# A change to a kernel

A Trainium2 kernel in raw Bass. Each change is traced through the code before it is run; then its result is given, and at the end why.

## The inputs

From the reference program:

~~~python
D_MODEL = 1024
BATCH = 1
SEQ = 128
DEPTH = 2
DEC_BATCH = 1
DEC_SEQ = 512
PAST_LEN = 128
GRID_W = 64
N_HEADS = 8
N_KV = 2
HEAD_DIM = 64
GQA = N_HEADS // N_KV
WINDOW = 128
BLOCK = 128
ATT_SCALE = HEAD_DIM ** -0.5
ROPE_BASE = 10000.0
ROPE_PAIRS = HEAD_DIM // 4
DN_HEADS = 4
DK = 128
DV = 128
DN_CONV = 5
CHUNK = 64
N_DIR = 2
ATT_Q = N_HEADS * HEAD_DIM
ATT_KV = N_KV * HEAD_DIM
DN_QK = DN_HEADS * DK
DN_V = DN_HEADS * DV
DN_CONV_CH = 2 * DN_QK + DN_V
MIX_WIDTH = ATT_Q + DN_V
IN_DIM = ATT_Q + 2 * ATT_KV + DN_CONV_CH + DN_V + 2 * N_DIR * DN_HEADS
SPLIT_POINTS = (ATT_Q, ATT_Q + ATT_KV, ATT_Q + 2 * ATT_KV, ATT_Q + 2 * ATT_KV + DN_CONV_CH,
                ATT_Q + 2 * ATT_KV + DN_CONV_CH + DN_V,
                ATT_Q + 2 * ATT_KV + DN_CONV_CH + DN_V + N_DIR * DN_HEADS)
N_EXPERTS = 16
N_GROUPS = 4
EXPERTS_PER_GROUP = N_EXPERTS // N_GROUPS
TOP_K = 2
D_FF = 512
EPS = 1e-6
kernel_name = "hybrid_swa_gdn_grouped_moe_diffusion_step"
~~~

The reference program's inputs, by name, type and shape:

~~~text
x_prompt: float32 [1, 128, 1024]
x_sample: float32 [1, 512, 1024]
cache_k: float32 [1, 2, 128, 2, 64]
cache_v: float32 [1, 2, 128, 2, 64]
state_dn: float32 [1, 2, 2, 4, 128, 128]
c: float32 [1, 1024]
c_ctx: float32 [1024]
w_ada: float32 [2, 1024, 6144]
b_ada: float32 [2, 6144]
norm_attn: float32 [2, 1024]
norm_ffn: float32 [2, 1024]
w_in: float32 [2, 1024, 2832]
conv_w: float32 [2, 5, 1536]
a_log: float32 [2, 2, 4]
dt_bias: float32 [2, 2, 4]
q_norm: float32 [2, 64]
k_norm: float32 [2, 64]
sink: float32 [2, 8]
o_norm: float32 [2, 128]
w_out: float32 [2, 1024, 1024]
router_w: float32 [1024, 16]
router_bias: float32 [16]
w_gate: float32 [2, 16, 1024, 512]
w_up: float32 [2, 16, 1024, 512]
w_down: float32 [2, 16, 512, 1024]
~~~

## The kernel

This version passes the check below. Parts that the changes do not touch are left out, as marked.

~~~python
from contextlib import ExitStack
import concourse.bass as bass
from concourse import mybir
import math
import numpy as np
ALU = mybir.AluOpType
ACT = mybir.ActivationFunctionType
AX = mybir.AxisListType
F32 = mybir.dt.float32
I32 = mybir.dt.int32
F32R = mybir.dt.float32r
P = 128
# ... lines 13 to 19 stand in the diff
GRID_W = 64
NH, NKV, HD = 8, 2, 64
GQA = NH // NKV
NDIR, DH, DK = 2, 4, 128
# ... lines 24 to 26 left out
ATT_Q, ATT_KV = NH * HD, NKV * HD
# ... lines 28 to 32 left out
NE, NG, EPG = 16, 4, 4
FF = 512
KF = FF // P
EPS = 1e-6
ATT_SCALE = HD ** -0.5
ROPE_BASE, PAIRS = 10000.0, HD // 4
HB = 64
LEVELS = [2, 4, 8, 16, 32]
BF16 = mybir.dt.bfloat16
PIECES, PIECE = 6, 2048
MAXC = 2 * T // P + NE - 1
ZERO = 256
BIG = 1e30
# ... lines 46 to 77 left out
    at, cols, out = 0, {}, []
# ... lines 79 to 83 left out
    return cols, np.ascontiguousarray(np.concatenate(out, axis=1))
# ... lines 85 to 92 left out
class Phase:
    def __init__(self, nc, ctx, name, l=0):
        self.nc, self.ctx, self.name, self.l, self.sems, self.soft = nc, ctx, name, l, [], []
    def sb(self, name, shape, dt=F32):
        return self.ctx.enter_context(self.nc.sbuf_tensor(f"{self.name}_{name}_{self.l}", shape, dt))
    def sem(self, name):
        s = self.ctx.enter_context(self.nc.semaphore(f"{self.name}_{name}_{self.l}"))
        self.sems.append(s)
        return s
# ... lines 102 to 105 left out
    def close(self):
        if self.soft:
            self.nc.gpsimd.dma_reset()
        for run in runs(s.num for s in self.sems):
            self.nc.gpsimd.sem_clear(run)
        self.nc.all_engine_barrier()
class Chain:
    def __init__(self, eng, sem):
        self.eng, self.sem, self.n = eng, sem, 0
    def link(self, ins):
        self.n += 1
        ins.then_inc(self.sem, 1)
        self.eng.wait_ge(self.sem, self.n)
def col(ap, n=P):
    return ap.unsqueeze(2).to_broadcast([ap.shape[0], ap.shape[1], n])
def row(ap, m):
# ... lines 122 to 254 stand in the diff
        src = A.w_in[l:l + 1].rearrange("a (k p) n -> p (a k) n", p=P)
        eng.dma_start(G.first_view, src[:, :, Q0:Q0 + 512]).then_inc(G.q_in, 16)
    if rows:
        for n, dst in enumerate(G.mod_view):
            eng.dma_start(dst, A.mod_rows[l][:, n * D:(n + 1) * D].partition_broadcast(P)).then_inc(G.mod_in, 16)
def x_stats(ph, G, l, act, junk, ready):
    sq, lns = ph.sem("x_sq_done"), ph.sem("x_ln_done")
    for t in range(NT):
        ready(t)
        if t:
            act.wait_ge(sq, t)
        act.activation(junk, G.x[:, t, :], ACT.Square, accum_out=G.rstd[:, l, t:t + 1]).then_inc(sq, 1)
    act.wait_ge(sq, NT)
    act.activation(G.rstd[:, l, :], G.rstd[:, l, :], ACT.Ln, bias=G.eps[:, :], scale=1.0 / D).then_inc(lns, 1)
    act.wait_ge(lns, 1)
    return act.activation(G.rstd[:, l, :], G.rstd[:, l, :], ACT.Exp, scale=-0.5)
class Adaln:
    def __init__(self, ph, G, A, l, which, hi_of, lo_of, rows, junk):
        self.ph, self.G, self.A, self.l, self.which, self.hi_of, self.lo_of = ph, G, A, l, which, hi_of, lo_of
# ... lines 274 to 284 stand in the diff
            act.activation(self.hi_of(t, half), self.turned_half(t, half), ACT.Copy).then_inc(self.act_took, 1)
    def turned_half(self, t, half):
        return self.G.ps[:, 2 * (t % 2) + half, :].rearrange("p (k n) -> p k n", k=4)
# ... lines 288 to 295 stand in the diff
        dve.scalar_tensor_tensor(out=self.rows[:, b, :], in0=G.x[:, t, :], scalar=self.rstd[:, t:t + 1],
                                 in1=self.scale[:, c, :], op0=ALU.mult, op1=ALU.mult).then_inc(self.scaled, 1)
        dve.wait_ge(self.scaled, t + 1)
        dve.tensor_tensor(self.rows[:, b, :], self.rows[:, b, :], self.shift[:, c, :], ALU.add).then_inc(self.h_ready, 1)
# ... lines 300 to 318 left out
def projection_phase(nc, l, A, G, M):
    QKH = NH + NKV
    NQK = 2 * DH
    with ExitStack() as ctx:
        ph = Phase(nc, ctx, "projection", l)
        h_hi = ph.sb("hT_hi", [P, KD, T], F32R)
        KH = KD // 2
        flat = lambda a: a[:, :, :].rearrange("p a b -> p (a b)")
# ... lines 327 to 334 left out
        at = [0]
# ... lines 336 to 338 left out
        ring, raw, cvs, gain = carve(RS, KD, 512), carve(RC, LINE), carve(RC, OUTL), carve(QKH, HD)
        kctx, cwr = carve(ATT_KV), carve(P)[0:NCONV * CT, :]
        spare = M.kv[:, NT * DNV:2 * NT * DNV]
        ada = Adaln(ph, G, A, l, 0, hi_of, lo_of, spare[:, 0:2 * D].rearrange("p (a n) -> p a n", a=2), flat(cvs)[:, 0:D])
        cwT = ph.sb("cwT", [P, NCONV * CT])
        ss, rs = ph.sb("qk_ss", [P, NT, QKH]), ph.sb("qk_rs", [P, NT, QKH])
# ... lines 345 to 355 left out
        loaded = [ph.sem(f"in_loaded{i}") for i in range(RS)]
# ... lines 357 to 359 left out
        s_ = {n: ph.sem(n) for n in names}
# ... lines 361 to 373 left out
        BC = 136
# ... lines 375 to 381 left out
        blocks = [(QG, slice(P * b, P * (b + 1))) for b in range(4)] + [(KVG, slice(BC * b, BC * (b + 1))) for b in range(2)]
        QB, KVB = 4, 2
# ... lines 384 to 386 left out
        def raw_block(n, of=ring):
            g, cols = blocks[n]
            return of[:, g % RS, :, cols]
        def high_block(n):
            g, cols = blocks[n]
            return c_hi[:, (n - CB0) % 2] if CB0 <= n < ZB0 else high_of(g)[:, :, cols]
        def low_block(dve, n):
            dve.wait_ge(s_["w_hi"], n + 1)
            dve.tensor_tensor(raw_block(n, ring_r), raw_block(n), high_block(n).bitcast(F32), ALU.subtract).then_inc(s_["w_lo"], 1)
        with nc.Block() as block:
# ... lines 397 to 404 stand in the diff
                    if g == KVG:
                        sp.wait_ge(ada.h_ready, NT)
# ... lines 407 to 427 left out
            def _(pool):
                pool.memset(raw[:, :, :], 0.0).then_inc(s_["pads"], 1)
# ... lines 430 to 518 left out
            def _(act):
# ... lines 520 to 545 left out
                def high(n):
                    g = blocks[n][0]
                    act.wait_ge(*((G.q_in, 16 * (l + 1)) if g == QG else (loaded[g % RS], landed[g])))
                    if CB0 + 2 <= n < ZB0:
                        act.wait_ge(s_["chan"], n - CB0 - 1)
# ... lines 551 to 561 stand in the diff
                        ada.act_take(act, t + 1)
# ... lines 563 to 628 left out
            def _(dve):
# ... lines 630 to 674 left out
# ... lines 675 to 689 stand in the diff
                        for n in range(QB, CB0):
                            low_block(dve, n)
# ... lines 692 to 739 left out
                for t in range(NT):
# ... lines 741 to 746 stand in the diff
    PER = GQA
    assert PAIRN == PER * NT
    with ExitStack() as ctx:
        ph = Phase(nc, ctx, "mixer", l)
# ... lines 751 to 766 left out
        names = ("chain par_in s_in s_zero yf_zero s_out r_p g_p kq_p x0_p t1_p xx_p yy_p t1l_p yl_p ks_p xz_p qs_p qku_p ds_p "
                 "e_done b_done bl_done n1_done nt_done y0_done qk_done x0_done t1_done x_done y_done yf_done t1l_done yo_done "
# ... lines 769 to 774 stand in the diff
# ... lines 775 to 785 left out
        flat = lambda a: a.rearrange("p h n -> p (h n)")
        half = lambda b: slice(HB * b, HB * (b + 1))
        bank = lambda b: G.ps[:, b, :].rearrange("p (h n) -> p h n", h=DH)
        blocks = lambda b, c=0: G.ps[:, b, 256 * c:256 * (c + 1)].rearrange("p (h n) -> p h n", h=DH)
        with nc.Block() as block:
            @block.sync
            def _(sp):
# ... lines 793 to 807 stand in the diff
                    return pool.tensor_tensor(NTb[:, slot, d], Bt[:, d], row(G.c(f"level{level}_{d}"), DH), ALU.mult)
# ... lines 809 to 835 left out
            def _(pe):
# ... lines 837 to 864 left out
                def values(n):
# ... lines 866 to 869 left out
                    for i, x in enumerate(run):
                        for kv in range(NKV):
                            v = (vctx[:, half(kv)] if x == NT else
                                 G.qkv[:, x, ATT_Q + ATT_KV + kv * HD:ATT_Q + ATT_KV + (kv + 1) * HD])
                            mm = pe.matmul(G.ps[half(kv), 6, 0:P], v, pT[:, kv, i * P:(i + 1) * P],
                                           start=(i == 0), stop=(i == len(run) - 1))
                    mm.then_inc(s_["pv_p"], 1)
                def next_scores(n):
# ... lines 878 to 883 stand in the diff
                    mm.then_inc(s_[sem], 1)
                def eight(b, c, lhsT, rhs, sem):
# ... lines 886 to 974 left out
            def _(act):
# ... lines 976 to 983 left out
                def take(n):
# ... lines 985 to 990 stand in the diff
                        act.wait_ge(s_["r_p"], at(s, d))
                        for h in range(DH):
                            ins = act.activation(E[:, d, h, :], G.ps[:, d, h * P:(h + 1) * P], ACT.Exp,
                                                 bias=M.bias[:, d, tt[d], h:h + 1])
# ... lines 995 to 1026 left out
            def _(dve):
# ... lines 1028 to 1032 left out
                def stats(n):
# ... lines 1034 to 1043 left out
                                                     op0=ALU.mult, op1=ALU.min))
# ... lines 1045 to 1050 stand in the diff
                    for kv in range(NKV):
                        ins = dve.tensor_scalar(pr[:, kv, 0:nk], pr[:, kv, 0:nk], rden[:, kv:kv + 1], None, ALU.mult)
# ... lines 1053 to 1128 left out
def tail_phase(nc, l, A, G, M, R):
    with ExitStack() as ctx:
# ... lines 1131 to 1137 stand in the diff
        mT, hT = G.qkvT[:, 0:DH, 0:T], G.qkvT[:, DH:DH + KD, 0:T]
        def pool_of(buffer):
            flat, at = buffer, [0]
            def take(*shape):
                at[0] += math.prod(shape)
                view = flat[:, at[0] - math.prod(shape):at[0]]
                if len(shape) == 1:
                    return view
                names = "abcd"[:len(shape)]
                return view.rearrange(f"p ({' '.join(names)}) -> p {' '.join(names)}", **dict(zip(names, shape)))
# ... lines 1148 to 1150 left out
        of_qkv = pool_of(G.qkv[:, :, :].rearrange("p t n -> p (t n)"))
# ... lines 1152 to 1159 stand in the diff
        mrow, mcol = of_k(P)[0:4 * KD, :], of_k(4 * KD)
        lg, sc = of_q(NT, NE), of_q(NT, NE)
        bi, slot, tmp2 = (of_k(NT, NE) for _ in range(3))
# ... lines 1163 to 1167 left out
        ge = ph.sb("ge", [P, 2 * NT, MAXC + 1])
# ... lines 1169 to 1179 stand in the diff
        s_ = {n: ph.sem(n) for n in names}
        with nc.Block() as block:
            @block.sync
            def _(sp):
# ... lines 1184 to 1197 left out
# ... lines 1198 to 1206 stand in the diff
                    sp.dma_start(R.raw[:, j, :], piece_of(A, l, 0, j)).then_inc(s_["raw_in"], 16)
# ... lines 1208 to 1215 stand in the diff
                pool.tensor_tensor(rows[:, b, :], rows[:, b, :], rstd[:, t:t + 1].to_broadcast([P, D]), ALU.mult).then_inc(s_["scaled"], 1)
                pool.wait_ge(s_["scaled"], NT + 1)
                pool.tensor_tensor(rows[:, b, :], rows[:, b, :], shift[:, 1, :], ALU.add).then_inc(s_["h_ready"], 1)
            @block.tensor
            def _(pe):
# ... lines 1221 to 1243 left out
                def logits(t, h):
                    pe.wait_ge(s_["x_took"], 2 * t + h + 1)
                    out = G.ps[:, BM, 0:NE] if t == NT - 1 else G.ps[:, BL, t * NE:(t + 1) * NE]
                    for k in range(4 * h, 4 * h + 4):
# ... lines 1248 to 1256 stand in the diff
                pe.transpose(G.ps[:, BL, 0:4 * KD], mrow[:, :], G.c("ident")[0:4 * KD, 0:4 * KD]).then_inc(s_["mrow_p"], 1)
# ... lines 1258 to 1268 left out
                for r in range(NR):
# ... lines 1270 to 1281 left out
                        pe.wait_ge(s_["rwc_done"], 1)
# ... lines 1283 to 1289 stand in the diff
                pe.wait_ge(s_["sel_ready"], 1)
                for t in range(NT):
                    mm = pe.matmul(G.ps[0:NE, BX + 1, 0:1], sel[:, t, :], G.onesb[:, 0:1], start=(t == 0), stop=(t == NT - 1))
                mm.then_inc(s_["cnt_p"], 1)
                for t in range(NT):
                    for u in range(t + 1):
# ... lines 1296 to 1306 stand in the diff
                                   start=(i == 0), stop=(i == 2 * NT - 1))
                mm.then_inc(s_["idx_p"], 1)
            @block.scalar
            def _(act):
# ... lines 1311 to 1319 left out
                def store(t):
                    act.wait_ge(s_["h_ready"], t + 1)
                    act.dma_start(A.h_table[t * P:(t + 1) * P, :], rows[:, t % 3, :]).then_inc(s_[f"h_out{t % 3}"], 16)
                act.activation(sqb, M.o[:, :, :], ACT.Square).then_inc(s_["sq_done"], 1)
                act.wait_ge(s_["ss_done"], 1)
                act.activation(rs[:, :, :], ss[:, :, :], ACT.Ln).then_inc(s_["ln_done"], 1)
                act.wait_ge(s_["ln_done"], 1)
# ... lines 1327 to 1334 stand in the diff
                    if h == 0 and t + 1 < NT:
# ... lines 1336 to 1350 left out
                act.activation(warm[:, 1:2], G.eps[:, :], ACT.Sigmoid)
# ... lines 1352 to 1361 stand in the diff
            def _(dve):
# ... lines 1363 to 1420 left out
                for r in range(NR):
# ... lines 1422 to 1427 left out
                    if h == 0 and t:
# ... lines 1429 to 1436 stand in the diff
                dve.wait_ge(s_["xt_p"], NR)
                dve.tensor_copy(hT[:, 4:8, last * P:T], G.ps[:, BX + 1, :].rearrange("p (k n) -> p k n", k=4)).then_inc(s_["x_took"], 1)
# ... lines 1439 to 1491 left out
                ch.link(dve.tensor_tensor(den[:, :], R.gates[:, 0, :], R.gates[:, 1, :], ALU.add))
# ... lines 1493 to 1500 stand in the diff
        ph = Phase(nc, ctx, "expert", l)
        raw = R.raw
        w_hi = ph.sb("w_hi", [P, PIECES, PIECE], F32R)
# ... lines 1504 to 1511 left out
        warm = ph.sb("warm", [P, 1])
# ... lines 1513 to 1538 left out
            def _(sp):
                with sp.Fori(0, NE - 1) as e:
                    for j in range(PIECES):
                        sp.wait_ge(w_lo_done, e * PIECES + (j + 1))
                        sp.dma_start(raw[:, j, :], piece_of(A, l, e + 1, j)).then_inc(raw_in[j], 16)
                if l + 1 < DEPTH:
                    sp.wait_ge(w_lo_done, (NE - 1) * PIECES + 4)
                    load_first(sp, A, G, l + 1, True, True)
                sp.wait_ge(w_lo_done, (NE - 1) * PIECES + 5)
                sp.dma_start(G.gate_view, A.mod_rows[l][:, 5 * D:6 * D].partition_broadcast(P)).then_inc(G.gate_in, 16)
# ... lines 1549 to 1628 left out
                def take(k):
                    act.wait_ge(xt_p, k + 2)
                    act.wait_ge(u_p, k + 1)
                    act.activation(x_hi[:, :], turned, ACT.Copy).then_inc(x_hi_done, 1)
# ... lines 1633 to 1679 left out
                def take(k):
                    dve.wait_ge(x_hi_done, k + 1)
                    dve.tensor_tensor(x_lo[:, :], turned, x_hi[:, :].bitcast(F32), ALU.subtract).then_inc(x_lo_done, 1)
# ... lines 1683 to 1718 left out
        ph = Phase(nc, ctx, "combine", l)
        yy = ph.sb("yy", [P, NT, 2, D])
        gate = G.gate_view
        junk = ph.sb("x_squares", [P, D])
        got = [ph.dma_sem(G.soft[f"y_got{t}"]) for t in range(NT)]
        first, both, gated, added, x_out = (ph.sem(n) for n in ("first", "both", "gated", "added", "x_out"))
        with nc.Block() as block:
            @block.sync
            def _(sp):
                if l + 1 == DEPTH:
                    for t in range(NT):
                        dst = A.y_prompt[0] if t == 0 else A.y_sample[0][(t - 1) * P:t * P, :]
                        sp.wait_ge(added, t + 1)
                        sp.dma_start(dst, G.x[:, t, :]).then_inc(x_out, 16)
                    sp.wait_ge(x_out, 16 * NT)
            @block.gpsimd
            def _(pool):
                for t in range(NT):
                    for n in range(2):
                        pool.indirect_dma_start(out=yy[:, t, n, :], out_offset=None, in_=A.y_table,
                                                in_offset=bass.IndirectOffsetOnAxis(ap=R.slots[:, n, t:t + 1], axis=0))\
                            .then_inc(got[t], 16)
                for t in range(NT):
                    pool.wait_ge(got[t], 32)
            @block.scalar
            def _(act):
                load_ln_exp(act)
                for t in range(NT):
                    act.wait_ge(got[t], 32)
                    act.activation(yy[:, t, 0, :], yy[:, t, 0, :], ACT.Copy, scale=R.gates[:, 0, t:t + 1]).then_inc(first, 1)
                if l + 1 < DEPTH:
                    x_stats(ph, G, l + 1, act, junk[:, :], lambda t: act.wait_ge(added, t + 1))
# ... lines 1751 to 1765 left out
def build(nc, A, const_cols, n_const, layers=DEPTH):
    with ExitStack() as top:
        def sb(name, shape, dt=F32, ctx=top):
            return ctx.enter_context(nc.sbuf_tensor(name, shape, dt))
        G = Names()
        G.ps = top.enter_context(nc.psum_tensor("ps", [P, 8, 512], F32))
        G.const = sb("consts_sb", [P, n_const])
        G.c = lambda name: G.const[:, const_cols[name][0]:const_cols[name][1]]
        G.x = sb("x_sb", [P, NT, D])
        G.eps, G.lnq = sb("eps", [P, 1]), sb("lnq", [P, 1])
        G.zero = sb("zero", [P, ZERO])
        G.eyeb, G.maskb = sb("eye_bf", [P, P], BF16), sb("mask_bf", [P, 2, P], BF16)
        G.onesb, G.beforeb = sb("ones_bf", [P, P], BF16), sb("before_bf", [P, P], BF16)
        def rounded(name, shape):
            with nc.sbuf_tensor(name, shape, F32R) as t:
                return t
        G.raw_r = rounded("shared_r", [P, PIECES * PIECE])
        G.raw = sb("shared", [P, PIECES * PIECE])
# ... lines 1784 to 1789 left out
        G.carve = carve
        G.first_view = carve(0, (KD, 512))
        G.mod_view = [carve(KD * 512 + n * 2 * D, (2, D)) for n in range(2)]
        G.gate_view = carve(4 * PIECE, (2, D))
# ... lines 1794 to 1807 stand in the diff
                R.slots = sb(f"slots_{l}", [P, 2, NT], I32, ctx=moe)
# ... lines 1809 to 1814 left out
                with ExitStack() as mixer:
# ... lines 1816 to 1821 left out
                    M = Names()
# ... lines 1823 to 1845 left out
    cols, consts = constants()
# ... lines 1847 to 1852 left out
    args["consts"] = nc.dram_tensor("in_consts", consts.shape, F32, kind="ExternalInput").ap()
    for name, shape in _OUTS:
        args[name] = nc.dram_tensor("out_" + name, shape, F32, kind="ExternalOutput").ap()
    A = Names()
    (A.x_prompt, A.x_sample, A.cache_k, A.cache_v, A.state_dn, A.c, A.c_ctx, A.w_ada, A.b_ada, A.norm_attn, A.norm_ffn,
     A.w_in, A.conv_w, A.a_log, A.dt_bias, A.q_norm, A.k_norm, A.sink, A.o_norm, A.w_out, A.router_w, A.router_bias,
     A.w_gate, A.w_up, A.w_down) = [args[name] for name in _INS]
    A.consts = args["consts"]
    A.y_prompt, A.y_sample, A.new_k, A.new_v, A.new_state = [args[name] for name, _ in _OUTS]
# ... lines 1862 to 1864 left out
~~~

## The check

Each version is built for the chip and then run in the instruction-level simulator with its race detector on. The run must end, and the outputs must be finite and agree with the reference within bounds. A version can fail by a data race, a semaphore race, a deadlock, NaN or inf, wrong values, a read of memory that it has not written, or a refusal by the build. The simulator fills memory that was never written with NaN and refuses most reads of bytes that still belong to an earlier tile. The race detector takes semaphore waits and drains, with what follows from them, as order. Queue order serves between TensorE's matmuls and transposes, except in the row-tile case below; on another engine it does not order a compute instruction's write after an earlier compute instruction's read, whatever the distance. It also counts as data races, when nothing orders them, two engines on one PSUM bank and 32-partition quadrant, reads included; two matmuls from different row tiles of one tiling mode into one bank and quadrant; and two Pool instructions in which different Q7 cores both read or both write the same 16 partitions, the cores being counted from each operand's start partition. A wait on an engine's compute instruction covers its earlier compute instructions. Most reads of SBUF or PSUM bytes last written under another tensor's name are refused, padding included.

## Change 1, to the kernel above

~~~diff
--- before.py
+++ after.py
@@ -13,7 +13,6 @@
 D = 1024
 KD = D // P
 DEPTH = 2
-SETUP_LAYERS = (0,)
 SEQ, DEC_SEQ, PAST = 128, 512, 128
 NT = (SEQ + DEC_SEQ) // P
 T = NT * P
@@ -122,133 +121,108 @@
     return ap.unsqueeze(1).to_broadcast([ap.shape[0], m, ap.shape[1]])
 def load_ln_exp(act):
     act.add_instruction(mybir.InstLoadActFuncSet(name=act.bass.get_next_instruction_name(), act_func_set_id=LN_EXP_SET))
-class Modulation:
-    ROUNDS, COLS, STRIP = 3, 2048, 32
-    def __init__(self, ph, G, A, l, slots, banks, tag, gains=None, rows=None):
-        self.G, self.A, self.l, self.ring, self.slots, self.banks = G, A, l, slots, len(slots), banks
-        self.rows = ph.sb(tag + "mod", [P, self.ROUNDS, 512]) if rows is None else rows
-        self.bias = ph.sb(tag + "ada_bias", [P, self.ROUNDS, 512])
-        self.gains = ph.sb(tag + "gains", [P, 512])[:, :] if gains is None else gains
-        self.loaded = [ph.sem(f"{tag}ada_loaded{i}") for i in range(self.slots)]
-        self.cleared, self.small_in = ph.sem(tag + "ada_cleared"), ph.sem(tag + "ada_small_in")
-        self.item_done, self.row_ready, self.rows_out = (ph.sem(tag + n) for n in ("ada_item", "mod_ready", "mod_out"))
+class FirstRows:
+    COLS, STRIP = 2048, 32
+    def __init__(self, ph, G, A, bank):
+        self.G, self.A, self.bank = G, A, bank
+        self.ring = ph.sb("ada_ring", [P, KD, self.COLS])
+        self.rows, self.bias, self.gains = (ph.sb(n, [P, 512]) for n in ("mod", "ada_bias", "gains"))
+        self.loaded = [ph.sem(f"ada_loaded{k}") for k in range(KD)]
+        self.cleared, self.small_in, self.rows_p, self.row_ready, self.rows_out = (
+            ph.sem(n) for n in ("ada_cleared", "ada_small_in", "ada_rows", "mod_ready", "mod_out"))
     def clear(self, pool):
-        pool.memset(self.bias[:, :, :], 0.0).then_inc(self.cleared, 1)
+        pool.memset(self.bias[:, :], 0.0).then_inc(self.cleared, 1)
         pool.memset(self.gains[:, :], 0.0).then_inc(self.cleared, 1)
     def load_small(self, eng):
-        A, l = self.A, self.l
+        A = self.A
         eng.wait_ge(self.cleared, 2)
-        bias = A.b_ada[l:l + 1, :].rearrange("a (r j n) -> a r j n", j=4, n=512)
         for j in range(4):
-            eng.dma_start(self.bias[self.STRIP * j:self.STRIP * j + 2, :, :],
-                          bias[:, :, j, :].to_broadcast([2, self.ROUNDS, 512])).then_inc(self.small_in, 16)
-            gain = (A.norm_ffn, A.norm_attn)[j // 2]
-            eng.dma_start(self.gains[self.STRIP * j:self.STRIP * j + 2, :],
-                          gain[l:l + 1, (j % 2) * 512:(j % 2 + 1) * 512].to_broadcast([2, 512])).then_inc(self.small_in, 16)
-    def load(self, eng, n):
-        r, k = n // KD, n % KD
-        if n >= self.slots:
-            eng.wait_ge(self.item_done, n - self.slots + 1)
-        eng.dma_start(self.ring[n % self.slots], self.A.w_ada[self.l, k * P:(k + 1) * P, r * self.COLS:(r + 1) * self.COLS])\
-           .then_inc(self.loaded[n % self.slots], 16)
-    def pe_item(self, pe, n):
-        r, k, slot = n // KD, n % KD, n % self.slots
-        pe.wait_ge(self.loaded[slot], 16 * (n // self.slots + 1))
-        if k == 0 and r >= len(self.banks):
-            pe.wait_ge(self.row_ready, (1, 3, 4)[r - len(self.banks)])
-        bank = self.banks[r % len(self.banks)]
+            at = slice(self.STRIP * j, self.STRIP * j + 2)
+            eng.dma_start(self.bias[at, :], A.b_ada[0:1, j * 512:(j + 1) * 512].to_broadcast([2, 512])).then_inc(self.small_in, 16)
+            if j >= 2:
+                eng.dma_start(self.gains[at, :], A.norm_attn[0:1, (j - 2) * 512:(j - 1) * 512].to_broadcast([2, 512])).then_inc(self.small_in, 16)
+    def load(self, eng, k):
+        eng.dma_start(self.ring[:, k, :], self.A.w_ada[0, k * P:(k + 1) * P, 0:self.COLS]).then_inc(self.loaded[k], 16)
+    def products(self, pe):
+        for k in range(KD):
+            pe.wait_ge(self.loaded[k], 16)
+            for j in range(4):
+                at = self.STRIP * j
+                mm = pe.matmul(self.G.ps[at:at + self.STRIP, self.bank, :], self.G.condT[:, k, :], self.ring[:, k, j * 512:(j + 1) * 512],
+                               start=(k == 0), stop=(k == KD - 1))
+        mm.then_inc(self.rows_p, 1)
+    def dve_rows(self, dve):
+        dve.wait_ge(self.small_in, 16 * 6)
+        dve.wait_ge(self.rows_p, 1)
+        dve.tensor_tensor(self.rows[:, :], self.G.ps[:, self.bank, :], self.bias[:, :], ALU.add).then_inc(self.row_ready, 1)
+        dve.wait_ge(self.row_ready, 1)
+        dve.scalar_tensor_tensor(out=self.rows[64:P, :], in0=self.rows[64:P, :], scalar=1.0, in1=self.gains[64:P, :],
+                                 op0=ALU.add, op1=ALU.mult).then_inc(self.row_ready, 1)
+    def store(self, eng):
+        eng.wait_ge(self.row_ready, 2)
         for j in range(4):
-            at = self.STRIP * j
-            mm = pe.matmul(self.G.ps[at:at + self.STRIP, bank, :], self.G.condT[:, k, :], self.ring[slot][:, j * 512:(j + 1) * 512],
-                           start=(k == 0), stop=(k == KD - 1))
-        mm.then_inc(self.item_done, 1)
-    def dve_row(self, dve, r):
-        if r == 0:
-            dve.wait_ge(self.small_in, 16 * 8)
-        dve.wait_ge(self.item_done, (r + 1) * KD)
-        dve.tensor_tensor(self.rows[:, r, :], self.G.ps[:, self.banks[r % len(self.banks)], :], self.bias[:, r, :],
-                          ALU.add).then_inc(self.row_ready, 1)
-        part = {0: slice(64, P), 2: slice(0, 64)}.get(r)
-        if part:
-            dve.wait_ge(self.row_ready, r + 1 + (r == 2))
-            dve.scalar_tensor_tensor(out=self.rows[part, r, :], in0=self.rows[part, r, :], scalar=1.0,
-                                     in1=self.gains[part, :], op0=ALU.add, op1=ALU.mult).then_inc(self.row_ready, 1)
-    READY = 5
-    def store(self, eng):
-        eng.wait_ge(self.row_ready, self.READY)
-        dst = self.A.mod_rows[self.l].rearrange("c (r j n) -> c r j n", j=4, n=512)
-        for j in range(4):
-            eng.dma_start(dst[:, :, j, :], self.rows[self.STRIP * j:self.STRIP * j + 2, :, :]).then_inc(self.rows_out, 16)
+            eng.dma_start(self.A.mod_rows[0][:, j * 512:(j + 1) * 512],
+                          self.rows[self.STRIP * j:self.STRIP * j + 2, :]).then_inc(self.rows_out, 16)
         eng.wait_ge(self.rows_out, 16 * 4)
-def setup_phase(nc, A, G, layers):
+def setup_phase(nc, A, G):
     with ExitStack() as ctx:
         ph = Phase(nc, ctx, "setup")
         crow = ph.sb("crow", [2 * KD, P])
         csig = ph.sb("csig", [2 * KD, P])
-        rings = [ph.sb(f"m{l}_ada_ring", [P, 5, Modulation.COLS]) for l in layers]
-        mods = [Modulation(ph, G, A, l, [ring[:, i, :] for i in range(5)], (2 + 2 * l, 3 + 2 * l), f"m{l}_")
-                for l, ring in zip(layers, rings)]
-        const_in, c_in, x_in = ph.sem("const_in"), ph.sem("c_in"), ph.sem("x_in")
+        junk = ph.sb("x_squares", [P, D])
+        first = FirstRows(ph, G, A, 2)
+        ident_in, const_in, c_in, x_in = (ph.sem(n) for n in ("ident_in", "const_in", "c_in", "x_in"))
         act_c, pe_c, cond_ready = ph.sem("act_c"), ph.sem("pe_c"), ph.sem("cond_ready")
-        NITEM = Modulation.ROUNDS * KD
-        blocks = ExitStack()
-        block = blocks.enter_context(nc.Block())
-        @block.sync
-        def _(sp):
-            sp.dma_start(crow[0:KD, :], A.c_ctx.rearrange("(k p) -> k p", p=P)).then_inc(c_in, 16)
-            sp.dma_start(crow[KD:2 * KD, :], A.c.rearrange("a (k p) -> (a k) p", p=P)).then_inc(c_in, 16)
-            sp.dma_start(G.c("ident"), A.consts[:, G.const_cols["ident"][0]:G.const_cols["ident"][1]]).then_inc(const_in, 16)
-            for m in mods:
-                for n in range(NITEM):
-                    m.load(sp, n)
-            sp.dma_start(G.x[:, 0, :], A.x_prompt[0]).then_inc(x_in, 16)
-            sp.dma_start(G.x[:, 1:NT, :], A.x_sample[0].rearrange("(t p) n -> p t n", p=P)).then_inc(x_in, 16)
-            rest = G.const_cols["ident"][1]
-            sp.dma_start(G.const[:, rest:], A.consts[:, rest:]).then_inc(const_in, 16)
-            load_first(sp, A, G, 0, True, False)
-            sp.wait_ge(x_in, 32)
-            sp.wait_ge(const_in, 32)
-        @block.gpsimd
-        def _(pool):
-            for m in mods:
-                m.clear(pool)
-        @block.scalar
-        def _(act):
-            act.wait_ge(c_in, 32)
-            act.activation(csig[:, :], crow[:, :], ACT.Silu).then_inc(act_c, 1)
-            load_ln_exp(act)
-            for m in mods:
-                m.load_small(act)
-            for m in mods:
-                m.store(act)
-        @block.tensor
-        def _(pe):
-            pe.wait_ge(const_in, 16)
-            pe.wait_ge(act_c, 1)
-            pe.transpose(G.ps[:, 0, 0:2 * KD], csig[:, :], G.c("ident")[0:2 * KD, 0:2 * KD]).then_inc(pe_c, 1)
-            pe.wait_ge(cond_ready, 4)
-            for m in mods:
-                for n in range(NITEM):
-                    m.pe_item(pe, n)
-        @block.vector
-        def _(dve):
-            dve.memset(G.zero[:, :], 0.0)
-            dve.memset(G.eps[:, :], EPS).then_inc(cond_ready, 1)
-            dve.memset(G.lnq[:, :], -0.5 * float(np.log(DK))).then_inc(cond_ready, 1)
-            dve.memset(G.condT[:, :, :], 0.0).then_inc(cond_ready, 1)
-            dve.wait_ge(pe_c, 1)
-            dve.wait_ge(cond_ready, 3)
-            dve.tensor_copy(G.condT[:, :, 0:2], G.ps[:, 0, 0:2 * KD].rearrange("p (c k) -> p k c", c=2)).then_inc(cond_ready, 1)
-            for m in mods:
-                for r in range(Modulation.ROUNDS):
-                    m.dve_row(dve, r)
-            dve.wait_ge(const_in, 32)
-            dve.tensor_copy(G.eyeb[:, :], G.c("ident"))
-            dve.tensor_copy(G.onesb[:, :], G.c("ones"))
-            dve.tensor_copy(G.beforeb[:, :], G.c("before"))
-            for d, tri in ((0, "upper"), (1, "lower")):
-                dve.tensor_scalar(G.maskb[:, d, :], G.c(tri), 1.0, BIG, ALU.subtract, ALU.mult)
-        blocks.close()
+        with nc.Block() as block:
+            @block.sync
+            def _(sp):
+                sp.dma_start(crow[0:KD, :], A.c_ctx.rearrange("(k p) -> k p", p=P)).then_inc(c_in, 16)
+                sp.dma_start(crow[KD:2 * KD, :], A.c.rearrange("a (k p) -> (a k) p", p=P)).then_inc(c_in, 16)
+                sp.dma_start(G.c("ident"), A.consts[:, G.const_cols["ident"][0]:G.const_cols["ident"][1]]).then_inc(ident_in, 16)
+                for k in range(KD):
+                    first.load(sp, k)
+                sp.dma_start(G.x[:, 0, :], A.x_prompt[0]).then_inc(x_in, 16)
+                sp.dma_start(G.x[:, 1:NT, :], A.x_sample[0].rearrange("(t p) n -> p t n", p=P)).then_inc(x_in, 16)
+                load_first(sp, A, G, 0, True, False)
+                rest = G.const_cols["ident"][1]
+                sp.dma_start(G.const[:, rest:], A.consts[:, rest:]).then_inc(const_in, 16)
+            @block.gpsimd
+            def _(pool):
+                first.clear(pool)
+            @block.scalar
+            def _(act):
+                act.wait_ge(c_in, 32)
+                act.activation(csig[:, :], crow[:, :], ACT.Silu).then_inc(act_c, 1)
+                load_ln_exp(act)
+                first.load_small(act)
+                first.store(act)
+                load_first(act, A, G, 0, False, True)
+                act.wait_ge(cond_ready, 1)
+                x_stats(ph, G, 0, act, junk[:, :], lambda t: act.wait_ge(x_in, 32))
+            @block.tensor
+            def _(pe):
+                pe.wait_ge(ident_in, 16)
+                pe.wait_ge(act_c, 1)
+                pe.transpose(G.ps[:, 0, 0:2 * KD], csig[:, :], G.c("ident")[0:2 * KD, 0:2 * KD]).then_inc(pe_c, 1)
+                pe.wait_ge(cond_ready, 4)
+                first.products(pe)
+            @block.vector
+            def _(dve):
+                dve.memset(G.eps[:, :], EPS).then_inc(cond_ready, 1)
+                dve.memset(G.lnq[:, :], -0.5 * float(np.log(DK))).then_inc(cond_ready, 1)
+                dve.memset(G.condT[:, :, :], 0.0).then_inc(cond_ready, 1)
+                dve.memset(G.zero[:, :], 0.0)
+                dve.wait_ge(pe_c, 1)
+                dve.wait_ge(cond_ready, 3)
+                dve.tensor_copy(G.condT[:, :, 0:2], G.ps[:, 0, 0:2 * KD].rearrange("p (c k) -> p k c", c=2)).then_inc(cond_ready, 1)
+                first.dve_rows(dve)
+                dve.wait_ge(ident_in, 16)
+                dve.wait_ge(const_in, 16)
+                dve.tensor_copy(G.eyeb[:, :], G.c("ident"))
+                dve.tensor_copy(G.onesb[:, :], G.c("ones"))
+                dve.tensor_copy(G.beforeb[:, :], G.c("before"))
+                for d, tri in ((0, "upper"), (1, "lower")):
+                    dve.tensor_scalar(G.maskb[:, d, :], G.c(tri), 1.0, BIG, ALU.subtract, ALU.mult)
         ph.close()
 def load_first(eng, A, G, l, queries, rows):
     if queries:
@@ -274,11 +248,8 @@
         self.shift, self.scale = G.mod_view
         self.rows, self.nrow, self.junk = rows, rows.shape[1], junk
         self.rstd = G.rstd[:, l, :]
-        self.rs = ph.sem("rstd_ready")
         self.scaled, self.h_ready = ph.sem("h_scaled"), ph.sem("h_ready")
         self.turned, self.act_took, self.dve_took = ph.sem("h_turned"), ph.sem("act_took"), ph.sem("dve_took")
-    def act_stats(self, act):
-        x_stats(self.ph, self.G, self.l, act, self.junk, lambda t: None).then_inc(self.rs, 1)
     def act_take(self, act, t):
         for half in range(2):
             act.wait_ge(self.turned, 2 * t + half + 1)
@@ -288,8 +259,6 @@
     def dve_tile(self, dve, t):
         G, c, b = self.G, int(t > 0), t % self.nrow
         if t == 0:
-            if self.l in SETUP_LAYERS:
-                dve.wait_ge(self.rs, 1)
             dve.wait_ge(G.mod_in, 32 * (self.l + 1))
         if t >= self.nrow:
             dve.wait_ge(self.turned, 2 * (t - self.nrow) + 2)
@@ -397,8 +366,6 @@
             @block.sync
             def _(sp):
                 src = A.w_in[l:l + 1].rearrange("a (k p) n -> p (a k) n", p=P)
-                if l in SETUP_LAYERS:
-                    load_first(sp, A, G, l, False, True)
                 for g, slices in enumerate(groups):
                     if g == QG:
                         continue
@@ -551,11 +518,8 @@
                     elif n >= ZB0:
                         act.wait_ge(s_["chan"], CT - 4 + (n - ZB0) + 1)
                     act.activation(high_block(n), raw_block(n), ACT.Copy).then_inc(s_["w_hi"], 1)
-                if l in SETUP_LAYERS:
-                    ada.act_stats(act)
-                else:
-                    for n in range(QB):
-                        high(n)
+                for n in range(QB):
+                    high(n)
                 ada.act_take(act, 0)
                 for t in range(NT):
                     if t + 1 < NT:
@@ -675,15 +639,9 @@
                 def normalize(ct):
                     dve.wait_ge(s_["rn_done"], ct + 1)
                     dve.tensor_tensor(G.qkvT[:, ct, :], G.qkvT[:, ct, :], rn, ALU.mult).then_inc(s_["normed"], 1)
-                if l in SETUP_LAYERS:
-                    dve.wait_ge(G.q_in, 16 * (l + 1))
-                    for n in range(QB):
-                        dve.tensor_copy(high_block(n), raw_block(n)).then_inc(s_["w_hi"], 1)
-                    for n in range(QB):
-                        low_block(dve, n)
                 for t in range(NT):
                     ada.dve_tile(dve, t)
-                    if t == 0 and l not in SETUP_LAYERS:
+                    if t == 0:
                         for n in range(QB):
                             low_block(dve, n)
                     if t == NT - 1:
@@ -741,6 +699,87 @@
                     dve.wait_ge(s_["kt_p"], t + 1)
                     dve.tensor_copy(M.krow[:, t, :], G.ps[:, t % 2, :]).then_inc(s_["k_taken"], 1)
         ph.close()
+class Units:
+    STRIP, N = 32, 128
+    NU = 6 * D // 512
+    def __init__(self, ph, G, A, l):
+        self.G, self.A, self.l = G, A, l
+        self.todo = [(l, u) for u in range(4, self.NU)] + [(l + 1, u) for u in range(4) if l + 1 < DEPTH]
+        self.left = G.qkv[:, :, 0:512]
+        flat = G.qkvT[:, 2 * DH:3 * DH, :].rearrange("p a n -> p (a n)")
+        self.right = flat[:, 0:(KD - NT) * 512].rearrange("p (k n) -> p k n", n=512)
+        at = (KD - NT) * 512
+        self.bias = flat[0:DEPTH * self.NU, at:at + 512]
+        self.scales = [c for c in self.todo if c[1] in (2, 3, 8, 9)]
+        self.gains = flat[:, at + 512:at + 512 + len(self.scales) * self.N].rearrange("p (a n) -> p a n", n=self.N)
+        self.rows = ph.sb("mod", [P, 2, self.N])
+        self.cleared, self.small_in, self.loaded, self.done, self.ready = (
+            ph.sem(n) for n in ("ada_cleared", "ada_small_in", "ada_in", "ada_done", "mod_ready"))
+        self.out = [ph.sem(f"mod_out{i}") for i in range(2)]
+    def bank(self, j=None):
+        return self.G.ps[:, 7, 0:self.N] if j is None else self.G.ps[self.STRIP * j:self.STRIP * (j + 1), 7, 0:self.N]
+    def clear(self, pool):
+        pool.memset(self.gains, 0.0).then_inc(self.cleared, 1)
+    def load_small(self, sp):
+        A = self.A
+        sp.dma_start(self.bias, A.b_ada.rearrange("l (u n) -> (l u) n", n=512)).then_inc(self.small_in, 16)
+        sp.wait_ge(self.cleared, 1)
+        for i, (l, u) in enumerate(self.scales):
+            gain, at = (A.norm_attn, (u - 2) * 512) if u < 4 else (A.norm_ffn, (u - 8) * 512)
+            for c in range(2):
+                sp.dma_start(self.gains[c:P:self.STRIP, i, :],
+                             gain[l:l + 1, at:at + 512].rearrange("a (j n) -> (a j) n", n=self.N)).then_inc(self.small_in, 16)
+    def load(self, sp, i):
+        l, u = self.todo[i]
+        src = self.A.w_ada[l].rearrange("(k p) n -> p k n", p=P)[:, :, u * 512:(u + 1) * 512]
+        sp.dma_start(self.left, src[:, 0:NT, :]).then_inc(self.loaded, 16)
+        sp.dma_start(self.right, src[:, NT:KD, :]).then_inc(self.loaded, 16)
+    def store(self, sp, i):
+        l, u = self.todo[i]
+        for c in range(2):
+            sp.dma_start(self.A.mod_rows[l][c:c + 1, u * 512:(u + 1) * 512].rearrange("a (j n) -> (a j) n", n=self.N),
+                         self.rows[c:P:self.STRIP, i % 2, :]).then_inc(self.out[i % 2], 16)
+    def all_transfers(self, sp):
+        for i in range(len(self.todo)):
+            if i:
+                sp.wait_ge(self.done, i)
+                self.load(sp, i)
+                sp.wait_ge(self.ready, i)
+                self.store(sp, i - 1)
+        sp.wait_ge(self.ready, len(self.todo))
+        self.store(sp, len(self.todo) - 1)
+        for i in range(2):
+            sp.wait_ge(self.out[i], 32 * (len(self.todo) // 2))
+    def of_pair(self, n):
+        return n - 1 if 0 < n <= len(self.todo) else None
+    def products(self, pe, n):
+        i = self.of_pair(n)
+        if i is None:
+            return
+        l, u = self.todo[i]
+        pe.wait_ge(self.loaded, 32 * (i + 1))
+        for k in range(KD):
+            piece = self.left[:, k, :] if k < NT else self.right[:, k - NT, :]
+            for j in range(4):
+                pe.matmul(self.bank(j), self.G.condT[:, k, :], piece[:, j * self.N:(j + 1) * self.N], start=(k == 0), stop=False)
+        pe.wait_ge(self.small_in, 16 * (1 + 2 * len(self.scales)))
+        at, rows = l * self.NU + u, DEPTH * self.NU
+        for j in range(4):
+            mm = pe.matmul(self.bank(j), self.G.c("ident")[0:rows, at:at + 1].to_broadcast([rows, self.STRIP]),
+                           self.bias[:, j * self.N:(j + 1) * self.N], start=False, stop=True)
+        mm.then_inc(self.done, 1)
+    def take(self, dve, n):
+        i = self.of_pair(n)
+        if i is None:
+            return
+        if i >= 2:
+            dve.wait_ge(self.out[i % 2], 32 * (i // 2))
+        dve.wait_ge(self.done, i + 1)
+        if self.todo[i] in self.scales:
+            dve.scalar_tensor_tensor(out=self.rows[:, i % 2, :], in0=self.bank(), scalar=1.0, in1=self.gains[:, self.scales.index(self.todo[i]), :],
+                                     op0=ALU.add, op1=ALU.mult).then_inc(self.ready, 1)
+        else:
+            dve.tensor_copy(self.rows[:, i % 2, :], self.bank()).then_inc(self.ready, 1)
 def mixer_phase(nc, l, A, G, M):
     LV = len(LEVELS)
     PAIRN = NT * GQA
@@ -769,6 +808,7 @@
                  "z_done u2_done w_done oz_done o2_done sg_done st_done o_done "
                  "sc_p stats exp_done norm_done pt_p pt_taken pv_p out_done").split()
         s_ = {n: ph.sem(n) for n in names}
+        units = Units(ph, G, A, l)
         def tiles(s):
             return (0, 0) if s == 0 else (s, NT - s)
         def at(s, d):
@@ -793,15 +833,16 @@
                 sp.dma_start(sinks[:, :], A.sink[l:l + 1, :].to_broadcast([P, NH])).then_inc(s_["par_in"], 16)
                 sp.dma_start(vctx[:, :], A.cache_v[0, l:l + 1].rearrange("a s k d -> (a s) (k d)")).then_inc(s_["par_in"], 16)
                 sp.dma_start(S[:, 1], A.state_dn[0, l:l + 1].rearrange("a d h k v -> k (a d) h v")).then_inc(s_["s_in"], 16)
-                if l == 0:
-                    dst = A.y_table.rearrange("(p c) n -> p (c n)", p=P).rearrange("p (m n) -> p m n", n=ZERO)
-                    sp.dma_start(dst, G.zero[:, :].unsqueeze(1).to_broadcast([P, MAXC * D // ZERO, ZERO])).then_inc(G.y_zero, 16)
+                units.load(sp, 0)
+                units.load_small(sp)
+                units.all_transfers(sp)
                 sp.wait_ge(G.y_zero, 16)
                 sp.wait_ge(s_["st_done"], at(0, 1))
                 sp.dma_start(A.new_state[0, l:l + 1].rearrange("a d h k v -> k (a d) h v"), S[:, 0]).then_inc(s_["s_out"], 16)
                 sp.wait_ge(s_["s_out"], 16)
             @block.gpsimd
             def _(pool):
+                units.clear(pool)
                 pool.memset(S[:, 0], 0.0).then_inc(s_["s_zero"], 1)
                 pool.memset(YF[:, :, :, :], 0.0).then_inc(s_["yf_zero"], 1)
                 def masked(slot, d, level):
@@ -878,6 +919,7 @@
                     if n:
                         values(n - 1)
                     scores(n)
+                    units.products(pe, n)
                 def four(b, lhsT, rhs, sem):
                     for h in range(DH):
                         mm = pe.matmul(G.ps[:, b, h * P:(h + 1) * P], lhsT(h), rhs(h), start=True, stop=True)
@@ -985,6 +1027,9 @@
                     nk = len(pair(n)[2]) * P
                     act.wait_ge(s_["pt_p"], n + 1)
                     act.activation(pT[:, :, 0:nk], G.ps[:, 6:8, 0:nk], ACT.Copy).then_inc(s_["pt_taken"], 1)
+                if l == 0:
+                    dst = A.y_table.rearrange("(p c) n -> p (c n)", p=P).rearrange("p (m n) -> p m n", n=ZERO)
+                    act.dma_start(dst, G.zero[:, :].unsqueeze(1).to_broadcast([P, MAXC * D // ZERO, ZERO])).then_inc(G.y_zero, 16)
                 for s in range(NT):
                     tt, n0 = tiles(s), s * PER
                     for d in range(2):
@@ -1045,6 +1090,7 @@
                     dve.tensor_tensor(sx[:, :], nm[:, :], sink[:, j, :], ALU.add).then_inc(s_["stats"], 1)
                 def norm(n):
                     nk = len(pair(n)[2]) * P
+                    units.take(dve, n)
                     dve.wait_ge(s_["exp_done"], n + 1)
                     ch.link(dve.tensor_tensor(rden[:, :], rsum[:, :], es[:, :], ALU.add))
                     ch.link(dve.reciprocal(rden[:, :], rden[:, :]))
@@ -1131,7 +1177,7 @@
         ph = Phase(nc, ctx, "tail", l)
         KA = ATT_Q // P
         NR = 2 * NT
-        BM, BL, BO, NOB, BN, BX = 0, 1, 2, 3, 5, 6
+        BM, BL, BO, NOB, BX = 0, 1, 2, 3, 6
         wo, gate, tmp, gain = (G.carve(a, s) for a, s in ((0, (KD, D)), (KD * D, (2, D)), ((KD + 2) * D, (2, 512)), ((KD + 3) * D, (DK,))))
         rows = M.kv[:, 0:3 * D].rearrange("p (b n) -> p b n", n=D)
         sqb = M.kv[:, 0:NT * DNV].rearrange("p (t n) -> p t n", n=DNV)
@@ -1152,8 +1198,8 @@
         shift = of_q(2, D)
         scale = ph.sb("scale2", [P, 2, D])
         ss, rs = ph.sb("o_ss", [P, NT, DH]), ph.sb("o_rs", [P, NT, DH])
-        slot_a, onep = of_qkv(2 * D), of_qkv(NT * P).bitcast(BF16).rearrange("p (i n) -> p i n", n=P)
-        junk, gains, warm = of_qkv(512), of_qkv(512), ph.sb("warm", [P, 2])
+        onep = of_qkv(NT * P).bitcast(BF16).rearrange("p (i n) -> p i n", n=P)
+        junk, warm = of_qkv(512), ph.sb("warm", [P, 2])
         ss2, ms, lnv, rstd = ph.sb("x_ss", [P, NT, 2]), ph.sb("x_ms", [P, NT]), ph.sb("x_ln", [P, NT]), ph.sb("x_rstd", [P, NT])
         rw, rwc = of_k(KD, NE), of_q(2, KD, NE)
         rb, brow = ph.sb("rb", [P, NE]), of_q(NT, NE)
@@ -1169,11 +1215,6 @@
         onec = ph.sb("chunk_hot", [P, 2 * NT, MAXC], BF16)
         cidx, pp = ph.sb("chunk_of", [P, 2 * NT]), ph.sb("place_of", [P, 2 * NT])
         tokc = ph.sb("token_hot", [P, 2 * NT, 2, MAXC], BF16)
-        nxt = None
-        if l + 1 < DEPTH and l + 1 not in SETUP_LAYERS:
-            slots = [slot_a, M.kv[:, 3 * D:5 * D]]
-            nxt = Modulation(ph, G, A, l + 1, slots, (BN,), "m_", gains, G.z[:, 0:3, :])
-        NITEM = Modulation.ROUNDS * KD
         names = ("wa_in wd_in gain_in gate_in mrow_in row2_in rt_in raw_in h_out0 h_out1 h_out2 chain sq_done ss_done ln_done rs_done z_done mix_ready turned "
                  "m_took out_p mul_done x_done xt_p x_took x_sq ms_done lnx rstd_done scaled h_ready mrow_p mcol_done rwc_done "
                  "brow_p brow_done logit_p lg_done sig_done sel_ready cnt_p pos_p nch_done base_p hot_done idx_p tables").split()
@@ -1198,9 +1239,6 @@
                 sp.dma_start(gate, A.mod_rows[l][:, 2 * D:3 * D].partition_broadcast(P)).then_inc(s_["gate_in"], 16)
                 sp.dma_start(shift, A.mod_rows[l][:, 3 * D:4 * D].partition_broadcast(P)).then_inc(s_["row2_in"], 16)
                 sp.dma_start(scale[:, :, :], A.mod_rows[l][:, 4 * D:5 * D].partition_broadcast(P)).then_inc(s_["row2_in"], 16)
-                if nxt:
-                    for n in range(NITEM - 2):
-                        nxt.load(sp, n)
                 sp.wait_ge(s_["out_p"], NR)
                 sp.wait_ge(s_["x_done"], NR)
                 for j in range(PIECES):
@@ -1208,8 +1246,6 @@
                 sp.wait_ge(s_["raw_in"], 16 * PIECES)
             @block.gpsimd
             def _(pool):
-                if nxt:
-                    nxt.clear(pool)
                 t, b = NT - 1, (NT - 1) % 3
                 pool.wait_ge(s_["scaled"], NT)
                 pool.wait_ge(s_["rstd_done"], NT)
@@ -1248,9 +1284,6 @@
                         mm = pe.matmul(out, hT[:, k, t * P:(t + 1) * P], rwc[:, int(t > 0), k, :], start=(k == 0), stop=(k == KD - 1))
                     if h:
                         mm.then_inc(s_["logit_p"], 1)
-                def items(a, b):
-                    for n in range(a, b) if nxt else ():
-                        nxt.pe_item(pe, n)
                 pe.wait_ge(s_["wa_in"], 32)
                 part(0, True)
                 pe.wait_ge(s_["mrow_in"], 64)
@@ -1283,7 +1316,6 @@
                     if r % 2 and r >= 3:
                         logits((r - 3) // 2, 0)
                         logits((r - 3) // 2, 1)
-                    items(2 * r, 2 * r + 2)
                 logits(NT - 1, 0)
                 x_turn(NR - 1)
                 logits(NT - 1, 1)
@@ -1296,11 +1328,9 @@
                         mm = pe.matmul(G.ps[:, BX, t * NE:(t + 1) * NE], (G.onesb if u < t else G.beforeb)[:, :], sel[:, u, :],
                                        start=(u == 0), stop=(u == t))
                 mm.then_inc(s_["pos_p"], 1)
-                items(2 * NR, NITEM - 2)
                 pe.wait_ge(s_["nch_done"], 1)
                 pe.matmul(G.ps[:, BX + 1, 32:32 + NE + 1], nch[:, 0:1].to_broadcast([NE, P]), G.c("before")[0:NE, 0:NE + 1],
                           start=True, stop=True).then_inc(s_["base_p"], 1)
-                items(NITEM - 2, NITEM)
                 pe.wait_ge(s_["hot_done"], 1)
                 for i in range(2 * NT):
                     mm = pe.matmul(G.ps[:, BO, 0:2 * MAXC], onep[:, i, :], tokc[:, i].rearrange("p a c -> p (a c)"),
@@ -1327,8 +1357,6 @@
                 act.activation(rs[:, :, :], rs[:, :, :], ACT.Exp, scale=-0.5).then_inc(s_["rs_done"], 1)
                 act.activation(G.z[:, :, :], G.z[:, :, :], ACT.Silu).then_inc(s_["z_done"], 1)
                 load_ln_exp(act)
-                if nxt:
-                    nxt.load_small(act)
                 take_m(0)
                 for r in range(NR):
                     t, h = r // 2, r % 2
@@ -1352,10 +1380,6 @@
                 act.wait_ge(s_["lg_done"], 2)
                 act.activation(sc[:, :, :], lg[:, :, :], ACT.Sigmoid).then_inc(s_["sig_done"], 1)
                 store(NT - 1)
-                if nxt:
-                    for n in range(NITEM - 2, NITEM):
-                        nxt.load(act, n)
-                    nxt.store(act)
                 for b in range(3):
                     act.wait_ge(s_[f"h_out{b}"], 16 * len(range(b, NT, 3)))
             @block.vector
@@ -1429,8 +1453,6 @@
                         if t == 1:
                             dve.wait_ge(s_["row2_in"], 32)
                         h_rows(t - 1)
-                    if nxt and r in (3, 7):
-                        nxt.dve_row(dve, r // 4)
                 last = NT - 1
                 dve.wait_ge(s_[f"h_out{last % 3}"], 16)
                 dve.tensor_tensor(rows[:, last % 3, :], G.x[:, last, :], scale[:, 1, :], ALU.mult).then_inc(s_["scaled"], 1)
@@ -1493,8 +1515,6 @@
                 ch.link(dve.reciprocal(den[:, :], den[:, :]))
                 for n in range(2):
                     ch.link(dve.tensor_tensor(R.gates[:, n, :], R.gates[:, n, :], den[:, :], ALU.mult))
-                if nxt:
-                    nxt.dve_row(dve, Modulation.ROUNDS - 1)
         ph.close()
 def expert_phase(nc, l, A, G, R):
     with ExitStack() as ctx:
@@ -1794,14 +1814,14 @@
         G.rstd = sb("rstd", [P, layers, NT])
         G.q_in, G.mod_in, G.gate_in = (top.enter_context(nc.semaphore(n)) for n in ("first_weights_in", "first_rows_in", "gate_rows_in"))
         G.y_zero = top.enter_context(nc.semaphore("y_zero"))
-        G.condT = sb("condT", [P, KD, Modulation.STRIP])
+        G.condT = sb("condT", [P, KD, FirstRows.STRIP])
         G.const_cols = const_cols
         G.soft = {n: top.enter_context(nc.semaphore(n)) for n in
                   ["gathered"] + [f"y_got{t}" for t in range(NT)]}
         A.mod_rows = [nc.dram_tensor(f"mod_rows{l}", [2, 6 * D], F32, kind="Internal").ap() for l in range(layers)]
         A.h_table = nc.dram_tensor("h_table", [T, D], F32, kind="Internal").ap()
         A.y_table = nc.dram_tensor("y_table", [MAXC * P, D], F32, kind="Internal").ap()
-        setup_phase(nc, A, G, SETUP_LAYERS)
+        setup_phase(nc, A, G)
         for l in range(layers):
             with ExitStack() as moe:
                 R = Names()
~~~

### Trace

1. The diff, in order.
- `SETUP_LAYERS` goes. `Modulation` becomes `FirstRows`: bank 2, `ada_ring`, `mod`, `ada_bias`, `gains`, eight `loaded` semaphores, columns 0:2048 of `mod_rows[0]`.
- `setup_phase`: one ring, `ident_in` split from `const_in`, `load_first(act, ..., False, True)` and `x_stats` for layer 0.
- `Adaln` loses `rs` and `act_stats`. Projection loses its layer 0 branches.
- New `Units`: `G.qkv[:, :, 0:512]`, `G.qkvT` blocks 8 to 11, bank 7 columns 0:128, seven semaphores, `rows`.
- Mixer: SP runs the transfers, Pool clears, PE calls `products` after `scores(n)`, DVE calls `take` in `norm`. The `y_table` zeroing moves to ACT.
- Tail: all `nxt` work goes, and the carving of `of_qkv` shifts.

2. `FirstRows` counts. `clear` makes 2 increments, and `load_small` waits 2. It issues four bias and two gain transfers, 96 in all, and `dve.wait_ge(self.small_in, 16 * 6)` matches. Each `loaded[k]` gets one transfer and a wait of 16. Increments on `row_ready` are 2, and `store` waits 2. `rows_out` reaches 64 and is waited at 64.

3. `FirstRows` values. Strip j covers columns 512j to 512j+511. Strips 2 and 3 are columns 1024:2048, the attention scale, and get `norm_attn` from (j-2)*512. The second DVE operation works on partitions 64:P. `condT[:, k, :]` has 32 columns, so each matmul fills its whole quadrant. All 128 partitions of bank 2 are written, and the DVE read sees nothing unwritten. Bias and gain padding comes from the Pool memsets, ordered through `cleared` and then `small_in`.

4. Does setup read `eps` or `x` too early? ACT waits `cond_ready` 1, and the first increment on it is the `eps` memset. All four increments are DVE's, in order. `x_stats` waits `x_in` 32 on each tile, which is both transfers. `junk` is rewritten only after `sq` reaches t. `load_ln_exp` precedes Ln and Exp. Closed.

5. Clearing at the phase end: is a DMA still open on a phase semaphore? SP no longer waits. `x_in` 32 is met on ACT, `const_in` 16 and `ident_in` 16 on DVE, `c_in` 32 on ACT. The only transfers left open count on `G.q_in` and `G.mod_in`, which `close` does not clear. The barrier orders the last Exp, as it does for `combine`, where the same unincremented return is used.

6. `mod_view` in layer 0. ACT waits `rows_out` 64 before it reads `mod_rows[0]`, so the DRAM read follows the write. The destination is `shared`, which no setup instruction touches apart from `first_view`, at 0:4096 against 4096:8192. In projection `dve.wait_ge(G.mod_in, 32 * (self.l + 1))` is 32. The KVG load waits `ada.h_ready`, NT. ACT now runs `high(n)` with `G.q_in` at 16, and DVE runs `low_block` after tile 0, waiting `w_hi` n+1. The counts for `w_hi` stay at 4 for these blocks. `rstd` for layer 0 is written before the setup barrier. Closed.

7. Do the `Units` operands fit? NT is 5 and T is 640. `left` is 5 by 512 for k 0 to 4, and `right` 3 by 512 for k 5 to 7, giving 1536 words. `bias` is 1536:2048 on 24 partitions. Layer 0 has scales (0,8), (0,9), (1,2), (1,3), so `gains` is 2048:2560. With `G.qkvT` OUTL = 644 wide, four blocks hold 4*644 = 2576, so it fits. Layer 1 needs 256 words of gains.

8. Values. Layer 0 `todo` is units 4 to 11 of layer 0 and 0 to 3 of layer 1, 12 in all; layer 1 has 8. Units 8 and 9 are columns 4096:5120, which the tail loads as `scale`, and take `norm_ffn` at (u-8)*512. Units 2 and 3 take `norm_attn`. The bias matmul picks row l*12+u with a column of the identity, broadcast to 32 columns; K is 24 for both operands, each starting at partition 0. Columns of strip j are u*512+j*128, and the store of partitions c, 32+c, 64+c, 96+c writes them in that order. For each quadrant `start` is set at k=0 only, and the clear covers only that quadrant, per the Trainium skill's PSUM page. The four groups therefore do not wipe each other.

9. Row tiles: K is 128 and then 24 into one quadrant. A 24-row operand sits in another tiling size, at row 0, so these are not two row tiles of one mode. Queue order serves.

10. Semaphores by hand. `load(0)` gives `loaded` 32. PE at n=1 waits 32 and `small_in` 16*(1+8)=144: one bias and eight gain transfers. `done` becomes 1. SP then loads item 1 and waits `ready` 1 before storing item 0. Middle, i=4: DVE waits `out[0]` 64, from stores 0 and 2. The next increment of `out[0]` needs `ready` 5, so no other transfer can fill the count. Last, i=11: `out[1]` 160, and the end waits are 192, six stores of 32 each. Layer 1 ends at 128. Reloading waits `done`, which covers the PE reads of the old piece. DVE reads `gains` after `done`, which follows PE's `small_in` wait.

11. Can it deadlock? `products(n)` needs only transfers, and item i's load needs `done` i from the previous product. The Pool memset is Pool's first instruction. DVE's `take` needs `products(n)`, issued right after `scores(n)`, on which `norm(n)` already depends through `exp_done`. Stores need `ready` from earlier norms. No cycle. There are 20 pairs, so 12 items finish.

12. Bank 7. ACT reads `G.ps[:, 6:8, 0:nk]` in `take(n-1)`. `values(n-1)` consumes that `pT` and stands before `products(n)`, so ordering passes through `pt_taken`, whose wait is in left-out lines. DVE reads bank 7 at the start of `norm(n)`. The transposes of pair n follow `norm_done`, which comes later on DVE and covers that read. The same chain protects the read of pair n-1 from `products(n)`.

13. Do `scores(n)` live in bank 7? If so, `products(n)` would overwrite them before the statistics and the exponential. The bank of the scores is in left-out lines. The printed lines give 6:8 to the transposes and 6 to the values, and do not place the scores. Nothing printed shows a collision, though this stays open.

14. Are Q rows and blocks 8 to 11 dead in the mixer? The printed mixer read of `G.qkv` starts at column ATT_Q + ATT_KV = 640, outside 0:512. No printed mixer line reads those blocks of `G.qkvT`; the rest is left out. Old tail code already loaded weights over the start of `G.qkv`, so nothing there is live after the mixer.

15. `y_zero`: issued once on ACT, in layer 0, and waited at 16 by SP before its phase ends; `G.zero` is filled before the setup barrier. `S[:, 0]` is stored later than before, and still after `st_done`. In the tail, `onep` and `junk` only move down inside `G.qkv`. Users of `slot_a`, `gains`, `BN` and `nxt` are removed together. `mod_rows[1]` columns 0:2048 are stored and waited in mixer 0, before the expert phase loads them.

16. Weighing. No printed line gives a fault. The riskiest new access is PE's write of bank 7 beside the attention work, closed on the DVE side by `take` standing ahead of `norm_done`, and left open only as to where the scores sit. The placement matches exactly the interval in which bank 7 is free between `pt_taken` and the next transposes. The forecast is a pass.

Verdict before the run: it passes the check (chance of passing: 77 in 100).

### Result

The version passed the check. It also gave the right result on a Trainium2 chip.

## Why change 1 passed

A near version failed with a semaphore race:

~~~text
SemaphoreRace: SP (I-66) increments semaphore 123:setup_const_in_0 from 16 to 32 and is not ordered after PE (I-113)'s wait for it >= 16, which can be met by SP (I-54) (incremented it to 16) and also by this update: on hardware the wait may pass after either.
~~~

From that version to this one:

~~~diff
--- before.py
+++ after.py
@@ -172,5 +172,5 @@
         junk = ph.sb("x_squares", [P, D])
         first = FirstRows(ph, G, A, 2)
-        const_in, c_in, x_in = ph.sem("const_in"), ph.sem("c_in"), ph.sem("x_in")
+        ident_in, const_in, c_in, x_in = (ph.sem(n) for n in ("ident_in", "const_in", "c_in", "x_in"))
         act_c, pe_c, cond_ready = ph.sem("act_c"), ph.sem("pe_c"), ph.sem("cond_ready")
         with nc.Block() as block:
@@ -179,5 +179,5 @@
                 sp.dma_start(crow[0:KD, :], A.c_ctx.rearrange("(k p) -> k p", p=P)).then_inc(c_in, 16)
                 sp.dma_start(crow[KD:2 * KD, :], A.c.rearrange("a (k p) -> (a k) p", p=P)).then_inc(c_in, 16)
-                sp.dma_start(G.c("ident"), A.consts[:, G.const_cols["ident"][0]:G.const_cols["ident"][1]]).then_inc(const_in, 16)
+                sp.dma_start(G.c("ident"), A.consts[:, G.const_cols["ident"][0]:G.const_cols["ident"][1]]).then_inc(ident_in, 16)
                 for k in range(KD):
                     first.load(sp, k)
@@ -202,5 +202,5 @@
             @block.tensor
             def _(pe):
-                pe.wait_ge(const_in, 16)
+                pe.wait_ge(ident_in, 16)
                 pe.wait_ge(act_c, 1)
                 pe.transpose(G.ps[:, 0, 0:2 * KD], csig[:, :], G.c("ident")[0:2 * KD, 0:2 * KD]).then_inc(pe_c, 1)
@@ -217,5 +217,6 @@
                 dve.tensor_copy(G.condT[:, :, 0:2], G.ps[:, 0, 0:2 * KD].rearrange("p (c k) -> p k c", c=2)).then_inc(cond_ready, 1)
                 first.dve_rows(dve)
-                dve.wait_ge(const_in, 32)
+                dve.wait_ge(ident_in, 16)
+                dve.wait_ge(const_in, 16)
                 dve.tensor_copy(G.eyeb[:, :], G.c("ident"))
                 dve.tensor_copy(G.onesb[:, :], G.c("ones"))
@@ -713,6 +714,7 @@
         self.gains = flat[:, at + 512:at + 512 + len(self.scales) * self.N].rearrange("p (a n) -> p a n", n=self.N)
         self.rows = ph.sb("mod", [P, 2, self.N])
-        self.cleared, self.small_in, self.loaded, self.done, self.ready, self.out = (
-            ph.sem(n) for n in ("ada_cleared", "ada_small_in", "ada_in", "ada_done", "mod_ready", "mod_out"))
+        self.cleared, self.small_in, self.loaded, self.done, self.ready = (
+            ph.sem(n) for n in ("ada_cleared", "ada_small_in", "ada_in", "ada_done", "mod_ready"))
+        self.out = [ph.sem(f"mod_out{i}") for i in range(2)]
     def bank(self, j=None):
         return self.G.ps[:, 7, 0:self.N] if j is None else self.G.ps[self.STRIP * j:self.STRIP * (j + 1), 7, 0:self.N]
@@ -737,5 +739,5 @@
         for c in range(2):
             sp.dma_start(self.A.mod_rows[l][c:c + 1, u * 512:(u + 1) * 512].rearrange("a (j n) -> (a j) n", n=self.N),
-                         self.rows[c:P:self.STRIP, i % 2, :]).then_inc(self.out, 16)
+                         self.rows[c:P:self.STRIP, i % 2, :]).then_inc(self.out[i % 2], 16)
     def all_transfers(self, sp):
         for i in range(len(self.todo)):
@@ -747,5 +749,6 @@
         sp.wait_ge(self.ready, len(self.todo))
         self.store(sp, len(self.todo) - 1)
-        sp.wait_ge(self.out, 32 * len(self.todo))
+        for i in range(2):
+            sp.wait_ge(self.out[i], 32 * (len(self.todo) // 2))
     def of_pair(self, n):
         return n - 1 if 0 < n <= len(self.todo) else None
@@ -771,5 +774,5 @@
             return
         if i >= 2:
-            dve.wait_ge(self.out, 32 * (i - 1))
+            dve.wait_ge(self.out[i % 2], 32 * (i // 2))
         dve.wait_ge(self.done, i + 1)
         if self.todo[i] in self.scales:
~~~

The easiest place to break is PE's wait for the identity in setup. SP sends two constant transfers, `G.c("ident")` first and `G.const[:, rest:]` last. In the kernel before the change both counted on `const_in`. That was safe because `load` made SP wait on `item_done` from item 5 on, before it issued the last transfer, and PE raises `item_done` only after its `const_in` wait.

`FirstRows.load` has its own slot for each k and waits for nothing, so that order is gone. The near version kept the shared semaphore. Its message names SP (I-66) raising `const_in` from 16 to 32, unordered with PE (I-113)'s wait for 16, which SP (I-54) was meant to meet. Here `pe.wait_ge(ident_in, 16)` has one possible source, and DVE waits on each semaphore for 16.

The rule is the message's. The DMA page gives the hardware ground: completion is not FIFO per issuing engine, and two transfers in flight on one semaphore can fill each other's count.

`Units.out` was likely a second race of the same kind: at i = 2 a wait for 32 on a single semaphore could be filled partly by store 1. The reported message does not name it, and that fault alone was not run. Two semaphores by parity, with `32 * (i // 2)`, remove it.

The trace in hindsight. The forecast was right. Step 10 decided for `out`: at i=4 the wait for 64 is met by stores 0 and 2 alone, since store 4 needs `ready` 5. For `ident_in` the trace only matched counts in step 5. It never asked why the semaphore was split, nor saw that the removed `item_done` waits had ordered the old shared one, so the main risk was not closed.

Step 16 is false in "left open only as to where the scores sit": step 12 also rested on the left-out `pt_taken` wait, and step 14 on left-out mixer readers of `G.qkv` and `G.qkvT`. The pass shows no checked collision in bank 7 and no reported fault from those readers. The recounts in steps 2, 7 and 10 hold: 96, 144, 160, 192, 128 and 2560, where `gains` ends.

To carry over. When a change removes the waits between two transfers that count on one semaphore, check whether those waits were what kept the second increment behind another engine's wait for the first, or behind the first increment itself.
